# Rescheduling of constant copies, gate-weight loads and the last residual tile across the attention phase and the first feed-forward groups

A Trainium2 kernel in Tile, reviewed for correctness before it was run.

## The reference

~~~python
import math
import jax
import jax.numpy as jnp
from jax import lax
import numpy as np
D_MODEL = 1024
BATCH = 1
SEQ = 2048
DEPTH = 1
DEC_BATCH = 8
DEC_SEQ = 8
PAST_LEN = 4096
PAGE_SIZE = 128
HEAD_DIM = 64
ATT_HEADS = (D_MODEL // 2) // HEAD_DIM
ATT_KV_HEADS = ATT_HEADS // 4
ATT_GROUP = ATT_HEADS // ATT_KV_HEADS
WINDOW = 128
ATT_BLOCK = WINDOW
ROPE_THETA = 10000.0
GLA_HEADS = 4
GLA_DK = (D_MODEL // 4) // GLA_HEADS
GLA_DV = (D_MODEL // 2) // GLA_HEADS
GLA_RANK = 16
GLA_GATE_TEMP = 16.0
GLA_CHUNK = 16
D_FF = 4 * D_MODEL
ATT_WIDTH = ATT_HEADS * HEAD_DIM
KV_WIDTH = ATT_KV_HEADS * HEAD_DIM
GLA_KW = GLA_HEADS * GLA_DK
GLA_VW = GLA_HEADS * GLA_DV
MIX_WIDTH = ATT_WIDTH + GLA_VW
IN_WIDTH = ATT_WIDTH + 2 * KV_WIDTH + 2 * GLA_KW + 2 * GLA_VW + GLA_RANK
EPS = 1e-6
kernel_name = "hymba_swa_sink_gla_sandwich_step"
def rms_norm(x, g):
    xf = x.astype(jnp.float32)
    y = xf * lax.rsqrt(jnp.mean(xf * xf, axis=-1, keepdims=True) + EPS)
    return (y * g.astype(jnp.float32)).astype(x.dtype)
def rope(x, pos):
    half = HEAD_DIM // 2
    inv = ROPE_THETA ** (-jnp.arange(half, dtype=jnp.float32) / half)
    ang = pos.astype(jnp.float32)[:, None] * inv[None, :]
    cos = jnp.cos(ang)[:, None, :]
    sin = jnp.sin(ang)[:, None, :]
    xf = x.astype(jnp.float32)
    x1, x2 = xf[..., :half], xf[..., half:]
    return jnp.concatenate([x1 * cos - x2 * sin, x2 * cos + x1 * sin], axis=-1).astype(x.dtype)
def sink_softmax(scores, mask, sink):
    scores = jnp.where(mask, scores, -jnp.inf)
    m = jnp.maximum(jnp.max(scores, axis=-1, keepdims=True), sink)
    p = jnp.exp(scores - m)
    return p / (jnp.sum(p, axis=-1, keepdims=True) + jnp.exp(sink - m))
def swa_banded(q, k, v, sinks):
    B, T = q.shape[:2]
    L = ATT_BLOCK
    nb = T // L
    qb = q.reshape(B, nb, L, ATT_KV_HEADS, ATT_GROUP, HEAD_DIM)
    kb = k.reshape(B, nb, L, ATT_KV_HEADS, HEAD_DIM)
    vb = v.reshape(B, nb, L, ATT_KV_HEADS, HEAD_DIM)
    kk = jnp.concatenate([jnp.concatenate([jnp.zeros_like(kb[:, :1]), kb[:, :-1]], 1), kb], 2)
    vv = jnp.concatenate([jnp.concatenate([jnp.zeros_like(vb[:, :1]), vb[:, :-1]], 1), vb], 2)
    scores = jnp.einsum('bnqhgd,bnkhd->bnhgqk', qb, kk,
                        preferred_element_type=jnp.float32) * (HEAD_DIM ** -0.5)
    qi = jnp.arange(L)[:, None] + L
    ki = jnp.arange(2 * L)[None, :]
    rel = qi - ki
    band = (rel >= 0) & (rel < WINDOW)
    blk_ok = (jnp.arange(nb)[:, None] > 0) | (jnp.arange(2 * L)[None, :] >= L)
    mask = (band[None] & blk_ok[:, None, :])[None, :, None, None]
    sink = sinks.astype(jnp.float32).reshape(ATT_KV_HEADS, ATT_GROUP, 1, 1)
    p = sink_softmax(scores, mask, sink)
    out = jnp.einsum('bnhgqk,bnkhd->bnqhgd', p.astype(v.dtype), vv)
    return out.reshape(B, T, ATT_WIDTH)
def swa_window(q, k_all, v_all, sinks):
    B, T = q.shape[:2]
    qg = q.reshape(B, T, ATT_KV_HEADS, ATT_GROUP, HEAD_DIM)
    scores = jnp.einsum('bqhgd,bkhd->bhgqk', qg, k_all,
                        preferred_element_type=jnp.float32) * (HEAD_DIM ** -0.5)
    rel = (jnp.arange(T)[:, None] + WINDOW) - jnp.arange(WINDOW + T)[None, :]
    mask = (rel >= 0) & (rel < WINDOW)
    sink = sinks.astype(jnp.float32).reshape(ATT_KV_HEADS, ATT_GROUP, 1, 1)
    p = sink_softmax(scores, mask, sink)
    out = jnp.einsum('bhgqk,bkhd->bqhgd', p.astype(v_all.dtype), v_all)
    return out.reshape(B, T, ATT_WIDTH)
def gla_chunked(q, k, v, log_a, s0):
    B, T = q.shape[:2]
    C = math.gcd(T, GLA_CHUNK)
    n = T // C
    f32 = jnp.float32
    qc = q.astype(f32).reshape(B, n, C, GLA_HEADS, GLA_DK) * (GLA_DK ** -0.5)
    kc = k.astype(f32).reshape(B, n, C, GLA_HEADS, GLA_DK)
    vc = v.astype(f32).reshape(B, n, C, GLA_HEADS, GLA_DV)
    b = jnp.cumsum(log_a.reshape(B, n, C, GLA_HEADS, GLA_DK), axis=2)
    causal = jnp.tril(jnp.ones((C, C), dtype=bool))[:, :, None, None]
    diff = b[:, :, :, None] - b[:, :, None, :]
    k_rel = jnp.exp(jnp.where(causal, diff, -jnp.inf)) * kc[:, :, None]
    attn = jnp.einsum('bnthk,bntshk->bnhts', qc, k_rel)
    o_intra = jnp.einsum('bnhts,bnshv->bnthv', attn, vc)
    b_last = b[:, :, -1:]
    q_dec = qc * jnp.exp(b)
    k_dec = kc * jnp.exp(b_last - b)
    a_blk = jnp.exp(b_last[:, :, 0])
    def step(S, xs):
        qd, kd, vv, ab = xs
        o = jnp.einsum('bthk,bhkv->bthv', qd, S)
        S = ab[..., None] * S + jnp.einsum('bthk,bthv->bhkv', kd, vv)
        return S, o
    xs = (jnp.moveaxis(q_dec, 1, 0), jnp.moveaxis(k_dec, 1, 0),
          jnp.moveaxis(vc, 1, 0), jnp.moveaxis(a_blk, 1, 0))
    S, o_inter = lax.scan(step, s0, xs)
    o = o_intra + jnp.moveaxis(o_inter, 0, 1)
    return o.reshape(B, T, GLA_HEADS, GLA_DV), S
def hybrid_layer(x, pos, k_win, v_win, s0, w_in, w_gk2, b_gk, g_gla, sinks, w_out,
                 g_mix_pre, g_mix_post, g_ffn_pre, g_ffn_post, w_up, w_down):
    B, T, _ = x.shape
    h = rms_norm(x, g_mix_pre)
    proj = jnp.einsum('btd,de->bte', h, w_in)
    widths = (ATT_WIDTH, KV_WIDTH, KV_WIDTH, GLA_KW, GLA_KW, GLA_VW, GLA_VW, GLA_RANK)
    points, acc = [], 0
    for wdt in widths[:-1]:
        acc += wdt
        points.append(acc)
    q, k, v, gq, gk, gv, gr, glr = jnp.split(proj, points, axis=-1)
    q = rope(q.reshape(B, T, ATT_HEADS, HEAD_DIM), pos)
    k = rope(k.reshape(B, T, ATT_KV_HEADS, HEAD_DIM), pos)
    v = v.reshape(B, T, ATT_KV_HEADS, HEAD_DIM)
    if k_win is None:
        attn = swa_banded(q, k, v, sinks)
        k_all, v_all = k, v
    else:
        k_all = jnp.concatenate([k_win.astype(k.dtype), k], axis=1)
        v_all = jnp.concatenate([v_win.astype(v.dtype), v], axis=1)
        attn = swa_window(q, k_all, v_all, sinks)
    new_k = k_all[:, -WINDOW:]
    new_v = v_all[:, -WINDOW:]
    log_a = jax.nn.log_sigmoid(
        (jnp.einsum('btr,rk->btk', glr, w_gk2) + b_gk).astype(jnp.float32)) / GLA_GATE_TEMP
    if s0 is None:
        s_init = jnp.zeros((B, GLA_HEADS, GLA_DK, GLA_DV), jnp.float32)
    else:
        s_init = s0.astype(jnp.float32)
    o, s_new = gla_chunked(gq.reshape(B, T, GLA_HEADS, GLA_DK), gk.reshape(B, T, GLA_HEADS, GLA_DK),
                           gv.reshape(B, T, GLA_HEADS, GLA_DV),
                           log_a.reshape(B, T, GLA_HEADS, GLA_DK), s_init)
    o = rms_norm(o, g_gla) * jax.nn.silu(gr.astype(jnp.float32)).reshape(B, T, GLA_HEADS, GLA_DV)
    gla_out = o.reshape(B, T, GLA_VW).astype(x.dtype)
    mix = jnp.einsum('bte,ed->btd', jnp.concatenate([attn.astype(x.dtype), gla_out], axis=-1), w_out)
    x = x + rms_norm(mix, g_mix_post)
    h = rms_norm(x, g_ffn_pre)
    u = jax.nn.relu(jnp.einsum('btd,df->btf', h, w_up))
    f = jnp.einsum('btf,fd->btd', u * u, w_down)
    x = x + rms_norm(f, g_ffn_post)
    return x, new_k, new_v, s_new.astype(x.dtype)
def setup_inputs(seed: int = 0) -> dict:
    key = jax.random.key(seed)
    ks = jax.random.split(key, 20)
    nrm = jax.random.normal
    f32 = jnp.float32
    return {
        "x_prompt": nrm(ks[0], (BATCH, SEQ, D_MODEL), f32),
        "x_sample": nrm(ks[1], (DEC_BATCH, DEC_SEQ, D_MODEL), f32),
        "cache_k": nrm(ks[2], (DEPTH, DEC_BATCH, WINDOW, ATT_KV_HEADS, HEAD_DIM), f32),
        "cache_v": nrm(ks[3], (DEPTH, DEC_BATCH, WINDOW, ATT_KV_HEADS, HEAD_DIM), f32),
        "state_gla": nrm(ks[4], (DEPTH, DEC_BATCH, GLA_HEADS, GLA_DK, GLA_DV), f32),
        "w_in": nrm(ks[5], (DEPTH, D_MODEL, IN_WIDTH), f32) * D_MODEL ** -0.5,
        "w_gk2": nrm(ks[6], (DEPTH, GLA_RANK, GLA_KW), f32) * GLA_RANK ** -0.5,
        "b_gk": 0.02 * nrm(ks[7], (DEPTH, GLA_KW), f32),
        "g_gla": 1.0 + 0.05 * nrm(ks[8], (DEPTH, GLA_DV), f32),
        "sinks": 0.5 * nrm(ks[9], (DEPTH, ATT_HEADS), f32),
        "w_out": nrm(ks[10], (DEPTH, MIX_WIDTH, D_MODEL), f32) * MIX_WIDTH ** -0.5,
        "g_mix_pre": 1.0 + 0.05 * nrm(ks[11], (DEPTH, D_MODEL), f32),
        "g_mix_post": 1.0 + 0.05 * nrm(ks[12], (DEPTH, D_MODEL), f32),
        "g_ffn_pre": 1.0 + 0.05 * nrm(ks[13], (DEPTH, D_MODEL), f32),
        "g_ffn_post": 1.0 + 0.05 * nrm(ks[14], (DEPTH, D_MODEL), f32),
        "w_up": nrm(ks[15], (DEPTH, D_MODEL, D_FF), f32) * D_MODEL ** -0.5,
        "w_down": nrm(ks[16], (DEPTH, D_FF, D_MODEL), f32) * D_FF ** -0.5,
    }
def reference(x_prompt, x_sample, cache_k, cache_v, state_gla, w_in, w_gk2, b_gk, g_gla, sinks,
              w_out, g_mix_pre, g_mix_post, g_ffn_pre, g_ffn_post, w_up, w_down):
    pos_p = jnp.arange(x_prompt.shape[1], dtype=jnp.int32)
    pos_s = PAST_LEN + jnp.arange(x_sample.shape[1], dtype=jnp.int32)
    yp, ys = x_prompt, x_sample
    kp, vp, sp, ksm, vsm, ssm = [], [], [], [], [], []
    for l in range(DEPTH):
        lw = (w_in[l], w_gk2[l], b_gk[l], g_gla[l], sinks[l], w_out[l],
              g_mix_pre[l], g_mix_post[l], g_ffn_pre[l], g_ffn_post[l], w_up[l], w_down[l])
        yp, k1, v1, s1 = hybrid_layer(yp, pos_p, None, None, None, *lw)
        ys, k2, v2, s2 = hybrid_layer(ys, pos_s, cache_k[l], cache_v[l], state_gla[l], *lw)
        kp.append(k1); vp.append(v1); sp.append(s1)
        ksm.append(k2); vsm.append(v2); ssm.append(s2)
    return (yp, ys, jnp.stack(kp), jnp.stack(vp), jnp.stack(sp),
            jnp.stack(ksm), jnp.stack(vsm), jnp.stack(ssm))
_drawn_inputs = setup_inputs
def setup_inputs(seed=0):
    import zlib
    import numpy as np
    out = dict(_drawn_inputs(seed))
    spreads = {}
    factors = {'b_gk': 6.329, 'sinks': 8.0}
    for name, (base, spread) in spreads.items():
        noise = np.random.default_rng([zlib.crc32(name.encode()), seed]).standard_normal(out[name].shape)
        drawn = base * np.exp(spread * noise) if base else spread * noise
        out[name] = jnp.asarray(drawn.astype(out[name].dtype))
    for name, factor in factors.items():
        out[name] = (out[name] * factor).astype(out[name].dtype)
    return out
~~~

## The kernel before

This version passed the check below.

Parts that the change does not touch are left out, as marked.

~~~python
from collections import deque
from contextlib import ExitStack
from itertools import chain, cycle, islice
import numpy as np
import concourse.bass as bass
import concourse.tile as tile
from concourse import mybir
from concourse.masks import make_identity
from concourse._compat import with_exitstack
F32 = mybir.dt.float32
F32R = mybir.dt.float32r
U8 = mybir.dt.uint8
AF = mybir.ActivationFunctionType
ALU = mybir.AluOpType
AX = mybir.AxisListType
PSUM = bass.MemoryType.PSUM
DRAM = bass.MemoryType.DRAM
P = 128
D = 1024
KT = D // P
T = 2048
NB = T // P
DB, DT = 8, 8
NS = DB * DT
W = 128
HD = 64
PAST = 4096
DFF = 4096
EPS = 1e-6
NTOK = T + NS
NTILE = NB + 1
A_W = 768
A_N = 384
G_W = 1552
G_AT = (0, 384, 768, 1152, 1552)
G_PAD = (384, 384, 384, 416)
LEVELS = (1, 2, 4, 8, 16, 32, 64)
NL = len(LEVELS)
S_LEVELS = (4, 2, 1)
SL = len(S_LEVELS)
FC = 256
NFC = DFF // FC
NSB = 2
BT = 512
NG = NSB * NFC
UP_ORDER, UP_FIRST = (1, 5, 7, 0, 6, 3, 8, 2, 9, 4), (1, 0, 2, 8, 5, 7, 9, 6, 3, 4)
DOWN_ORDER = (6, 1, 5, 7, 2, 3, 4)
H_EARLY, H_LATE = (1, 2), (3, 5, 7, 6, 4)
H_NEXT = {(1, 0): 1, (1, 8): 5, (1, 2): 7, (1, 4): 6, (2, 1): 3, (2, 5): 2}
SUM_AT = sorted([(g, 1) for g in range(2, NG) if not NFC - 3 < g < NFC + 2] + [(g, 4) for g in range(19, 30, 2)])
G_EARLY, G_LATE = (3, 0), (1, 2)
A_FILL = ((11, 2, 0), (10, 0, 2), (10, 0, 0), (12, 1, 0))
A_LEAD, A_SPLIT, A_PL_FIRST = 14, (2, 1, 0, 0), ()
A_PLAN = [(name, (int(at[0]), at[1])) for name, at in dict(
    first="1B", hi1="3B", x1="1B", lo1="0A", x0="0C", rest="3A", lo0="3A", junk="2A", turn="1A", rstd="1A", vl="3B"
).items()]
G_FIRST = (0, 1)
G_NEXT = (NB, *range(2, NB))
G_ORDER = (3, 0, 1, 2)
G_FILL, G_GM = (38, 14, 13), 9
G_LAST = 32
S_WAIT = (2, 3, 6)
WO_PARTS = ((), (0, 1, 2), (3, 4, 5), (6, 7))
B_ORDER = (*(j + b for j in range(4) for b in (0, 4)), NB, *(j + b for j in range(4) for b in (8, 12)))
def _level_tables(n, seg, levels):
# ... lines 66 to 69 left out
    for b in levels:
        start = t // (2 * b) * (2 * b)
        right = (t % (2 * b)) >= b
        cols.append(np.where(right, (k >= start + b) & (k <= t), (k > t) & (k < start + b)))
        mask = ((k // (2 * b)) == (t // (2 * b))) & ((k % (2 * b)) < b)
        masks.append(mask[:, right[0]])
    cols.append(same & (k <= t))
    suffix = same & (k > t)
    return (
# ... lines 79 to 82 left out
def _constants():
    f32 = np.float32
    inv = (10000.0 ** (-np.arange(HD // 2) / (HD // 2))).astype(f32)
    pos = np.concatenate([np.arange(T), PAST + np.tile(np.arange(DT), DB), np.zeros(NTILE * P - NTOK)])
# ... lines 87 to 91 left out
    amask = np.where(np.concatenate([s > q, s <= q], 1), f32(0), f32(1e38)).astype(f32)
    _, suf, msk = _level_tables(P, P, LEVELS)
    slev, ssuf, smsk = _level_tables(NS, DT, S_LEVELS)
    b4, j, t = np.unravel_index(np.arange(P), (4, 4, DT))
    smask = np.full((P, 2, W + NS), f32(-1e38), f32)
    for c in range(2):
        for r in range(P):
            smask[r, c, :W][np.arange(W) > t[r]] = 0
            b = c * 4 + b4[r]
            smask[r, c, W + b * DT : W + b * DT + t[r] + 1] = 0
    onehot = (np.arange(NS)[:, None] // DT == np.arange(DB)[None, :]).astype(f32)
    rest = [msk.reshape(P, -1), slev, ssuf, smsk.reshape(NS, -1), onehot]
    rest = np.concatenate([np.pad(a, ((0, P - len(a)), (0, 0))) for a in rest], 1)
    sel = (np.arange(4)[:, None] == j[None, :]).astype(f32)
    return {
        "c_sel": sel,
        "c_rope": rope,
        "c_amask": amask,
        "c_suf": suf,
        "c_rest": rest,
        "c_smask": smask,
# ... lines 113 to 115 left out
class InOrder:
    def __init__(self, tc, engine):
        self.tc, self.engine, self.last = tc, engine, None
    def __getattr__(self, name):
        call = getattr(self.engine, name)
        def queued(*a, **k):
            ins = call(*a, **k)
            if self.last is not None:
                how = mybir.DependencyInfo(mybir.DependencyClass.NoSync, mybir.DependencyReason.DATA)
                self.tc.add_manual_dep(ins.ins, self.last, how, reason="in order")
            self.last = ins.ins.name
            return ins
        return queued
@with_exitstack
def hybrid_step_kernel(ctx: ExitStack, tc: tile.TileContext, I, O):
# ... lines 131 to 140 left out
    def rows(i):
        return min(P, NTOK - i * P)
    def x_rows(i):
        return xp[i * P : (i + 1) * P, :] if i < NB else xs
# ... lines 145 to 147 left out
    def open_pool(name, side="left"):
        return tc.alloc_tile_pool(name=name, bufs=1, side=side, reuse_waits="tile")
    def bank(shape, kind, name):
        return ps.tile(shape, F32, tag=kind, name=name, bufs=1 if kind in "de" else 2)
    turns = {"aabb": 2, "cdce": 0, "cc": 0}
    def next_bank(kinds, name):
        turns[kinds] += 1
        return bank([P, 512], kinds[(turns[kinds] - 1) % len(kinds)], name)
    ps = ctx.enter_context(tc.tile_pool(name="ps", bufs=1, space=PSUM))
    cpool = ctx.enter_context(tc.tile_pool(name="cpool", bufs=1))
    dpool = ctx.enter_context(tc.tile_pool(name="dpool", bufs=1, space=DRAM))
    mix_d = [dpool.tile([P, KT, rows(i)], F32, name=f"mix_d{i}") for i in range(NTILE)]
    xt_d = [dpool.tile([P, 2, KT, rows(i)], F32, name=f"xt_d{i}") for i in range(NTILE)]
    h_d = [dpool.tile([P, 7, KT // 2, BT], F32, name=f"h_d{sb}") for sb in range(NSB)]
    s_d = [[dpool.tile([P, 7, BT], F32, name=f"s_d{sb}_{fc}") for fc in range(NFC)] for sb in range(NSB)]
    t_d = [dpool.tile([P, 4, 512], F32, name=f"t_d{fc}") for fc in range(NFC)]
    sm_d = dpool.tile([P, NFC, 2, 2 * NS], F32, name="sm_d")
    new_d = {name: dpool.tile([NS, P], F32, name=f"new_{name}") for name in "kv"}
    x1_d = [dpool.tile([rows(i), D], F32, name=f"x1_d{i}") for i in range(NTILE)]
    ident = cpool.tile([P, P], F32, name="ident")
    make_identity(nc, ident)
    half = cpool.tile([P, 1], F32, name="half")
    nc.vector.memset(half, -0.5)
    rstd_all = cpool.tile([P, NTILE], F32, name="rstd_all")
    def bcast(pool, src, n, name):
        t = pool.tile([P, n], F32, name=name)
        nc.sync.dma_start(t, src.partition_broadcast(P))
        return t
    def rsqrt_mean(pool, out, ssq, n, m, c=1, vector=nc.vector):
        v = pool.tile([P, c], F32, tag="rs_v", name="rs_v", bufs=4)
# ... lines 178 to 180 left out
    def folded(out, p_, scalar=nc.scalar, vector=nc.vector):
        scalar.activation(out, p_[NS:], AF.Copy)
        vector.tensor_tensor(out, out, p_[:NS], op=ALU.add)
        return out
    def split_copy(hi, lo, src, vector=nc.vector):
        nc.scalar.activation(hi, src, AF.Copy)
        vector.tensor_tensor(lo, src, f32(hi), op=ALU.subtract)
# ... lines 188 to 191 left out
    def load_raw(stg, k, c0, n, name, tag="w_raw", bufs=2):
        raw = stg.tile([P, n], F32, tag=tag, name=f"{name}_raw{k}", bufs=bufs)
        nc.sync.dma_start(raw, w_in[k * P : (k + 1) * P, c0 : c0 + n])
        return raw
    def three(ps, lh, ll, rh, rl, first, last, engine=nc.tensor):
        engine.matmul(ps, lh, rh, start=first, stop=False)
        engine.matmul(ps, lh, rl, start=False, stop=False)
        engine.matmul(ps, ll, rh, start=False, stop=last)
    gcol = cpool.tile([P, KT], F32, name="gcol")
# ... lines 201 to 205 left out
    def open_gw(chunks):
        p_ = open_pool(f"g_w{chunks[0]}", "right")
        for c in chunks:
            gw[c] = (p_, *(p_.tile([P, KT, G_PAD[c]], F32R, tag=f"w{c}{u}", name=f"wg{c}_{u}") for u in range(2)))
        return p_
    def load_gw(c, k, *stage):
        return c, k, load_raw(sp, k, A_W + G_AT[c], g_width(c), f"wg{c}", *stage)
    def split_gw(c, k, raw):
# ... lines 214 to 221 left out
    edge.tile([P, 64], F32, name="edge")
    ends = [edge.tile([P, 8], F32, tag=f"ssq{u}", name=f"ssq{u}") for u in range(2)]
    w_pools = [open_gw(G_EARLY[::-1])]
    wa_pool = open_pool("wa", "right")
    wh = wa_pool.tile([P, KT, A_W], F32R, name="wa_hi")
    wl = wa_pool.tile([P, KT, A_W], F32R, name="wa_lo")
# ... lines 228 to 230 left out
    sp.tile([P, 8], F32, name="a_edge")
# ... lines 232 to 235 left out
    def load_x(i):
        xs_in[i] = x = sp.tile([P, D], F32, tag="x", name=f"x_{i}", bufs=2)
        nc.sync.dma_start(x[: rows(i)], x_rows(i))
        ropes[i] = sp.tile([P, 2, HD], F32, tag="rope", name=f"rope_{i}", bufs=4)
        nc.sync.dma_start(ropes[i], I["c_rope"][i])
    def x_parts(i):
        return [sp.tile([P, KT, P], F32R, tag=t, name=f"{t}_{i}", bufs=2) for t in ("xh", "xl")]
# ... lines 243 to 255 left out
    def x_norm(i):
# ... lines 257 to 259 left out
        junk = sp.tile([P, D], mybir.dt.bfloat16, tag="kc", name=f"junk_{i}", bufs=1)
        ssq = sp.tile([P, 1], F32, tag="ssq", name=f"ssq_{i}", bufs=2)
# ... lines 262 to 267 left out
    def project(i, c, kind="a", wide=0):
# ... lines 269 to 274 left out
        for k, u in order:
# ... lines 276 to 279 left out
            yield
    def scaled(out, i, src):
        ac.activation(out, src, AF.Copy, scale=rstd_all[: rows(i), i : i + 1])
    def take_first(i):
        n = rows(i)
        qks[i] = sp.tile([P, 10, HD], F32, tag="qk", name=f"qk_{i}", bufs=2)
        scaled(qks[i].rearrange("p h d -> p (h d)")[:n, :A_N], i, proj.pop((i, 0))[:n, :A_N])
    def take_rest(i):
# ... lines 288 to 292 left out
        if i == NB:
            vals[i] = vn = sp.tile([NS, P], F32, tag="vv", name="vn", bufs=4)
            scaled(vn, i, vps)
            return lambda: None
        vals[i] = vv = sp.tile([P, 2, 2, HD], F32R, tag="vv", name=f"vv_{i}", bufs=4)
# ... lines 298 to 300 left out
        if i == NB - 1:
            vo = sp.tile([P, P], F32, tag="kc", name="vo", bufs=1)
# ... lines 303 to 306 left out
    def rotate(i, engine=nc.gpsimd):
        n = rows(i)
        qk, rope = qks.pop(i), ropes.pop(i)
        tb = sp.tile([P, 10, HD], F32, tag="tb", name=f"tb_{i}", bufs=1)
# ... lines 311 to 320 left out
        rots[i] = rot = sp.tile([P, 5, 2, HD], F32, tag="rot", name=f"rot_{i}", bufs=1)
# ... lines 322 to 330 left out
    def heads_T(i):
# ... lines 332 to 342 left out
        if i == NB:
            qs = sp.tile([P, DB, 4, DT], F32, tag="tb", name="qs", bufs=1)
            ac.activation(qs, pq[:, :, :NS].rearrange("p j (b t) -> p b j t", b=DB), AF.Copy, scale=0.125)
            kns = sp.tile([P, NS], F32, name="kns")
# ... lines 347 to 349 left out
        qs = [sp.tile([P, 4, P], F32R, tag=t, name=f"{t}_{i}", bufs=2) for t in ("qh", "ql")]
        ks = sp.tile([P, 2, 2, P], F32R, tag="kh", name=f"kh_{i}", bufs=2)
        kl = sp.tile([P, 2, 2, P], F32R, tag="kl", name=f"kl_{i}", bufs=2)
# ... lines 353 to 379 left out
    def unit(i, r, jj, mo):
# ... lines 381 to 385 left out
        s = sp.tile([P, 2, nk + 1], F32, tag="s", name=f"s_{u_}", bufs=3)
# ... lines 387 to 396 left out
        m = sp.tile([P, 2], F32, tag="m", name=f"m_{u_}", bufs=3)
# ... lines 398 to 403 left out
        den = sp.tile([P, 2], F32, tag="den", name=f"den_{u_}", bufs=3)
# ... lines 405 to 418 left out
        ph = sp.tile([P, nkt, 2 * P], F32R, tag="ph", name=f"ph_{u_}", bufs=2)
        pl = sp.tile([P, nkt, 2 * P], F32R, tag="pl", name=f"pl_{u_}", bufs=2)
# ... lines 421 to 436 left out
        else:
# ... lines 438 to 442 left out
            rest = sp.tile([P, 2 * P], F32, tag="spc", name=f"rest_{u_}", bufs=2)
# ... lines 444 to 449 left out
    def sample_unit(c, r, cached, kcs, mo):
# ... lines 451 to 453 left out
        if r == 0:
# ... lines 455 to 457 left out
            kcs[c] = sp.tile([P, 4, P], F32, tag="kc", name=f"kc_{c}", bufs=1)
# ... lines 459 to 468 left out
        s = sp.tile([P, W + NS], F32, tag="ss", name=f"ss_{r}_{c}", bufs=2)
        m = sp.tile([P, 1], F32, tag="sm", name=f"sm_{r}_{c}", bufs=2)
# ... lines 471 to 474 left out
        neg = sp.tile([P, 1], F32, tag="sneg", name=f"sneg_{r}_{c}", bufs=2)
        dv.tensor_scalar(neg, m, -1.0, None, op0=ALU.mult)
        es = sp.tile([P, 1], F32, tag="ses", name=f"ses_{r}_{c}", bufs=2)
        den = sp.tile([P, 1], F32, tag="sden", name=f"sden_{r}_{c}", bufs=2)
# ... lines 479 to 489 left out
        pc = sp.tile([P, 2, P], F32, tag="spc", name=f"spc_{r}_{c}", bufs=2)
# ... lines 491 to 512 left out
    def projecting(i, xT, chunks, act=nc.scalar):
        n = rows(i)
        for c in chunks:
# ... lines 516 to 518 left out
            for k in range(KT):
                for u, (x, w) in enumerate(products):
                    te.matmul(
                        p_[:, : g_width(c)], x[:, k, :], w[:, k, : g_width(c)],
                        start=k + u == 0, stop=k == KT - 1 and u == len(products) - 1,
                    )
                    yield
            if i not in gps:
                gps[i] = gp_pool.tile([P, G_W], F32, tag="gp", name=f"gp_{i}", bufs=2)
            out = gps[i][:n, G_AT[c] : G_AT[c + 1]]
            if i == NB:
                act.activation(out, p_[:NS, : g_width(c)], AF.Copy, scale=rstd_all[:n, i : i + 1])
                second = (s_sg, s_dec[:NS].rearrange("p g l t -> p (g l t)"))[c % 2][:, : g_width(c)]
                act.activation(second, p_[NS:, : g_width(c)], AF.Copy)
# ... lines 533 to 535 left out
            else:
                act.activation(out, p_[:, : g_width(c)], AF.Copy, scale=rstd_all[:n, i : i + 1])
            projected.add((i, c))
    def load_cache(name, c):
        t = sp.tile([P, 4, P], F32, tag=f"cache_{name}", name=f"c{name}_{c}", bufs=1)
        nc.sync.dma_start(t, I[f"cache_{name}"][0, c * 4 : c * 4 + 4].rearrange("b w h d -> w b (h d)"))
        return t
    def load_consts():
        raw = [gp_pool.tile([P, G_W], F32, tag="gp", name=f"c_raw{u}", bufs=2) for u in range(2)]
        nc.sync.dma_start(raw[0][:, :P], I["c_suf"])
        nc.sync.dma_start(raw[1][:, : I["c_rest"].shape[1]], I["c_rest"])
        suf = kp.tile([P, P], F32R, name="c_suf")
        nc.vector.tensor_copy(suf, raw[0][:, :P])
        at = [0]
        def part(n, shape, dtype):
            t = kp.tile([n, *shape], dtype, name=f"c_{at[0]}")
            w = int(np.prod(shape))
            src = raw[1][:n, at[0] : at[0] + w]
            nc.vector.tensor_copy(t.rearrange("p a b -> p (a b)") if len(shape) > 1 else t, src)
            at[0] += w
            return t
        msk = part(P, [NL, P // 2], U8)
        slev = part(NS, [(SL + 1) * NS], F32R)
        ssuf = part(NS, [NS], F32R)
        smsk = part(NS, [SL, NS // 2], U8)
        onehot = part(NS, [DB], F32)
        dmsk = kp.tile([P, P], U8, name="dmsk")
        nc.vector.tensor_copy(dmsk, ident)
        wgk = kp.tile([17, 256], F32, name="wgk")
        nc.sync.dma_start(wgk[:16], I["w_gk2"][0])
        nc.sync.dma_start(wgk[16:17], I["b_gk"])
        ggla = bcast(kp, I["g_gla"][0], P, "ggla")
        return wgk, suf, msk, slev, ssuf, smsk, dmsk, onehot, ggla
    amask = sp.tile([P, 2 * P], F32, name="amask")
    smask = sp.tile([P, 2, W + NS], F32, name="smask")
    sinkp = sp.tile([P, 2], F32, name="sinkp")
    def run(products, n=None):
        deque(products if n is None else islice(products, n), 0)
    def start():
        nonlocal sink
        raws = {}
        def raw(c, k):
            tag, bufs = stages[(c * KT + k) % len(stages)]
            raws[c, k] = load_raw(sp, k, c * A_N, A_N, f"wa{c}", tag, bufs)
        def split(c, k):
# ... lines 581 to 594 left out
        norms = []
        first = [project(i, 0, wide=4) for i in range(2)]
        second = [project(i, 1, "b") for i in range(2)]
        split_x(0, 0, "c")
# ... lines 599 to 601 left out
        for k in range(2, 4):
            split(0, k)
        run(first[0], 12)
        split_x(1, 0, "d")
        split_x(1, 1, "e")
        run(first[1], 12)
        for k in range(4, KT):
            split(0, k)
# ... lines 610 to 621 left out
        sel = sp.tile([4, P], F32, tag="kc", name="sel", bufs=1)
        nc.sync.dma_start(sel, I["c_sel"])
        sinkj = sp.tile([4, 2], F32, name="sinkj")
# ... lines 625 to 650 left out
        ac.activation(sinkp, pj, AF.Copy)
        run(fill, A_LEAD)
    def split_some(n):
        for _ in range(min(n, len(weights))):
            c, k, raw, stage = weights.popleft()
            split_gw(c, k, raw)
            if stage and late:
                weights.append((*load_gw(*late.popleft(), *stage), stage))
    early, late = (deque((c, k) for c in cs for k in range(KT)) for cs in (G_EARLY, G_LATE))
    weights = deque()
    fill = chain.from_iterable(project(i, c) for i in range(2, NTILE) for c in range(2))
    sink = None
    start()
    kcs, cached = {}, {}
    def units():
        for i in range(NB):
            mo = sp.tile([P, 4, P], F32, tag="mo", name=f"mo_{i}", bufs=2)
            for u in range(4):
                yield unit(i, u // 2, u % 2, mo)
        mo = sp.tile([P, 4, NS], F32, tag="mo", name="mo_s", bufs=2)
# ... lines 671 to 678 left out
    for i in range(NB):
        if i + 4 < NTILE:
            load_x(i + 4)
        if i == NB - 1:
            wa_pool.release()
            w_pools.append(open_gw(G_LATE[::-1]))
            for n in range(4):
                stage = ("w_raw", 2) if n % 2 else ("x", 2)
                weights.append((*load_gw(*late.popleft(), *stage), stage))
        elif i >= 3:
            for _ in range(min(2, len(early))):
                weights.append((*load_gw(*early.popleft()), None))
        store()
        if i == 4:
            wgk, suf, msk, slev, ssuf, smsk, dmsk, onehot, ggla = load_consts()
        if i == NB - 4:
            nc.sync.dma_start(smask, I["c_smask"])
            cached.update({(name, 0): load_cache(name, 0) for name in "kv"})
        if i >= NB - 2:
            t = i - NB + 2
            gxTs[t] = load_T(t, [sp.tile([P, KT, P], F32R, tag=x, name=f"g{x}_{t}", bufs=2) for x in ("xh", "xl")])
            fill = chain(fill, projecting(t, gxTs[t], G_EARLY, ac))
        new = i + 3 < NTILE
        todo["turn"] = lambda: run(rotate(i + 1))
        if i + 2 < NTILE:
            todo["first"] = lambda: take_first(i + 2)
            todo["rest"] = lambda: todo.update(vl=take_rest(i + 2))
        if new:
# ... lines 707 to 711 left out
        for u in range(4):
            for unit_ in (behind, now) if u in A_PL_FIRST else (now, behind):
                next(unit_, None)
            next(now)
            do(u, "A")
            later = next(queue)
            next(later)
            run(fill, A_FILL[u][0])
            next(behind, None)
            next(behind, None)
            run(fill, A_FILL[u][1])
            if u < 2 and new:
                hi, todo[f"x{u}"] = x_half(i + 3, u)
                hi()
            elif u == 2:
                todo.update(heads_T(i + 1))
            do(u, "X")
            run(fill, A_FILL[u][2])
            next(now)
            next(behind, None)
            next(ahead)
            next(now)
            do(u, "B")
            split_some(A_SPLIT[u] if i < NB - 1 else 1)
            next(now)
            do(u, "C")
            behind, now, ahead = now, ahead, later
    for left in todo.values():
# ... lines 740 to 742 left out
    for n in range(4):
# ... lines 744 to 746 left out
        if n == 0:
            cached["k", 1] = load_cache("k", 1)
        run(fill, 10)
        next(now)
        next(behind)
# ... lines 752 to 754 left out
        if later:
            next(later)
        run(fill, 13)
        next(now)
        next(behind, None)
# ... lines 760 to 764 left out
    next(behind)
    run(fill, 8)
    run(behind)
    store()
    run(fill)
    for name in "kv":
        win = O[f"{name}_win_sample"][0].rearrange("b w h d -> b w (h d)")
# ... lines 772 to 775 left out
    sp.tile([P, 112], F32, name="g_edge")
    def places(name, shape, n=1, kind=F32):
        return cycle([sp.tile(shape, kind, name=f"{name}{u}") for u in range(n)])
    S = [sp.tile([P, 2, 2 * P], F32, name=f"S{u}") for u in range(2)]
    glrT = [sp.tile([32, P], F32, name=f"glrT{u}") for u in range(2)]
    AT = sp.tile([P, 4, P], F32, name="AT")
    kds = places("kd", [P, 256], 2)
    ogs, mos = places("og", [P, 4, P]), places("mo", [P, 4, P])
    XK = sp.tile([P, 2, NL, P], F32, name="XK")
    XQ = sp.tile([P, 2, NL, 2, P // 2], F32, name="XQ")
# ... lines 786 to 791 left out
    def x_place(name, shape=(P, KT, P), kind=F32R):
        return [sp.tile(list(shape), kind, tag=f"gx{u}", name=f"gx{u}_{name}", bufs=2) for u in range(2)]
    x_first = x_place(G_NEXT[0])
    gp_s = sp.tile([P, G_W], F32, name="gp_s")
    s0_place = sp.tile([P, DB, P], F32, name="s0")
    s_dec = sp.tile([P, 2, SL + 1, NS], F32, name="s_dec")
    s_kd = sp.tile([NS, 256], F32, name="s_kd")
    s_xk = sp.tile([P, 2, SL, NS], F32, name="s_xk")
    s_xq = sp.tile([P, 2, SL, 2, NS // 2], F32, name="s_xq")
    s_qd = sp.tile([P, 2, 2, NS], F32, name="s_qd")
    s_at = sp.tile([NS, 4, NS], F32, name="s_at")
    s_oT = sp.tile([P, 4, NS], F32, name="s_oT")
    s_qk = sp.tile([P, 2, 2, NS], F32, name="s_qk")
    s_sg = sp.tile([NS, 512], F32, name="s_sg")
    s_kx = sp.tile([NS, 2, P], F32, name="s_kx")
# ... lines 807 to 882 left out
    def put_diagonal(i, at, gp, n):
        pr = next(prs)
        nc.vector.scalar_tensor_tensor(pr[:n], gp[:n, 0:256], 0.125, gp[:n, 256:512], op0=ALU.mult, op1=ALU.mult)
        dg = sp.tile([P, 4], F32, tag="dg", name=f"dg_{i}", bufs=2)
# ... lines 887 to 890 left out
    def finish_out(i, og_src, sg, n, kind):
        ssq = sp.tile([P, 4], F32, tag="ossq", name=f"ossq_{i}", bufs=2)
        junk = sp.tile([P, P], mybir.dt.bfloat16, tag="ojunk", name=f"ojunk_{i}", bufs=1)
        for h in range(4):
            nc.scalar.activation(junk[:n], og_src(h), AF.Square, accum_out=ssq[:n, h : h + 1])
        rs = sp.tile([P, 4], F32, tag="ors", name=f"ors_{i}", bufs=2)
# ... lines 897 to 1092 left out
    def load_mix(i, lo=None, hi=None):
# ... lines 1094 to 1102 left out
        m = p_.tile([P, 3, KT, P], F32R, tag=f"w{c}{(B_ORDER.index(i) + 1) % 2}", name=f"mt_{i}")
# ... lines 1104 to 1137 left out
    def load_wo(ks, c):
        parts = [gw[c][0].tile([P, 3, D], F32R, tag=f"w{c}{u}", name=f"wo{u}_{c}") for u in range(2)]
# ... lines 1140 to 1233 left out
    H = {}
    def h_place(sb, p):
        H[p] = [h_pools[p].tile([P, KT // 2, BT], F32R, tag=f"h{p}{u}", name=f"H{p}{u}_{sb}", bufs=1) for u in range(2)]
# ... lines 1237 to 1243 left out
    U, R = {}, {}
    open_pools(U, ("raw", "xs", "ah", "al", "bh", "bl", "st1", "t"), "u")
    xsT = U["xs"].tile([P, KT, 2 * NS], F32R, tag="x", name="xsT", bufs=1)
    open_pools(U, ("s13h", "s13l"), "u")
    open_pools(R, ("x",), "o")
    def t_place(half, shape, name):
        return U["t"].tile(shape, F32, tag=f"t{half}", name=name, bufs=1)
    def sums_place(sb, j):
        sums[sb, j] = U["st1"].tile([P, 7, KT // 2, P], F32, tag="st", name=f"ht_{sb}_{j}", bufs=1)
# ... lines 1253 to 1257 left out
    def load_x(i, sync=nc.sync):
        if i == B_ORDER[-1]:
            x = s_first[:, 4:6].rearrange("p a t -> p (a t)")
            return x, sync.dma_start(x, x_rows(i))
        x = R["x"].tile([P, D], F32, tag="x", name=f"bx_{i}", bufs=2)
        return x, sync.dma_start(x[: rows(i)], x_rows(i))
    res_x = {}
    for i in B_ORDER[:2]:
        res_x[i], loaded = load_x(i)
    sy = InOrder(tc, nc.sync)
    def residual(i, banks, scalar=nc.scalar, vector=nc.vector, tensor=nc.tensor, sync=nc.sync, kinds=None):
        n = rows(i)
        at, pair = B_ORDER.index(i), i in B_ORDER[-2:]
        x = res_x.pop(i, None) or load_x(i)[0]
        ssq = ends[at % 2]
        if i == B_ORDER[-1]:
            x1 = s_second[:, 4:6].rearrange("p a t -> p (a t)")
        else:
            x1 = hs_pool.tile([P, D], F32, tag=f"h{at % 2}", name=f"x1_{i}", bufs=1)
# ... lines 1277 to 1281 left out
        if at > 1:
            mean_square(i, banks, junk, scalar, vector)
        rs = ssq[:, 3:5]
        yield
        for c in range(2):
            cc = slice(c * 512, (c + 1) * 512)
            vector.scalar_tensor_tensor(
                x1[:n, cc], banks[c][:n], rs[:n, 0:1], gpost[:n, cc], op0=ALU.mult, op1=ALU.mult
            )
        yield
        vector.tensor_tensor(x[:n], x1[:n], x[:n], op=ALU.add)
        sync.dma_start(x1_d[i], x[:n])
        scalar.activation(x1[:n], x[:n], AF.Square, accum_out=ssq[:n, 2:3])
        rsqrt_mean(edge, rs[:n, 1:2], ssq[:n, 2:3], n, D, vector=vector)
        yield
        vector.scalar_tensor_tensor(x1[:n], x[:n], rs[:n, 1:2], gpre[:n], op0=ALU.mult, op1=ALU.mult)
        yield
        sb, j, second = i // 8, i % 4, i % 8 >= 4
        q = slice(j * P, (j + 1) * P)
        if pair:
            sums[i] = t_place(0, [P, 2, BT], "ht_last") if second else s_second[:, 2:4]
            order = (1, 0) if second else (0, 1)
        elif i < NB and not second and i:
            sums_place(sb, j)
        for h in range(2):
# ... lines 1307 to 1312 left out
            for k in range(4):
                tensor.transpose(pt[:, k, :n], x1[:n, (h * 4 + k) * P : (h * 4 + k + 1) * P], ident[:n, :n])
            if i == NB:
                split_copy(xsT[:, kk, :NS], xsT[:, kk, NS:], pt[:, :, :NS], vector)
# ... lines 1317 to 1360 left out
    def load_up(g):
# ... lines 1362 to 1364 left out
        raws[g] = [
            (hs_pool if other else U["raw"]).tile(
# ... lines 1367 to 1370 left out
        for c, raw in enumerate(raws[g]):
            sy.dma_start(raw, src[:, 4 * c : 4 * c + 4])
    def split_by(scalar, vector, hi, lo, src):
        scalar.activation(hi, src, AF.Copy)
        vector.tensor_tensor(lo, src, f32(hi), op=ALU.subtract)
    def split_up(g, which, scalar=ac, vector=dv):
        w = P if g >= NFC and not which else FC
        halves_[g, which] = parts = [
            U["ab"[which] + "hl"[u]].tile([P, KT // 2, w], F32R, tag="w", name=f"w{which}{u}_{g}", bufs=1) for u in range(2)
# ... lines 1380 to 1383 left out
    def sums_13(g):
        (a11, a21), (a12, a22) = quarters(g)
        sums[g] = t = U["t13"].tile([P, KT // 2, 2, P], F32, tag="t", name=f"t13_{g}", bufs=1)
# ... lines 1387 to 1393 left out
    def split_sums(g, n):
        halves_[g, n] = parts = [
            U[f"s{n}{'hl'[u]}"].tile([P, KT // 2, 2, P], F32R, tag="s", name=f"s{n}{u}_{g}", bufs=1) for u in range(2)
# ... lines 1397 to 1399 left out
    for n, i in enumerate(B_ORDER[3:-1], 1):
        early.append((i, out_proj(i)))
        run(residual(*early.pop(0), kinds="de" if n == 1 else None))
        if n == len(B_ORDER) - 5:
# ... lines 1404 to 1407 left out
            halves_[0, 13] = [
                U[f"s13{u}"].tile([P, KT // 2, 2, P], F32R, tag="s", name=f"s13{u}_0", bufs=1) for u in "hl"
# ... lines 1410 to 1440 left out
    s_first, s_second = (U[f"st{u}"].tile([P, 7, BT], F32, tag="st", name=f"st_{u}", bufs=1) for u in range(2))
# ... lines 1442 to 1448 left out
    fold = cpool.tile([P, NS], F32, name="fold")
# ... lines 1450 to 1465 left out
    def sum_down(g, at):
# ... lines 1467 to 1474 left out
        if k + 2 < len(SUM_AT) and SUM_AT[k + 2][0] // NFC == g // NFC:
            load_down(k + 2)
    def squared(t, src=None):
        ac.activation(t, t if src is None else src, AF.Relu)
        ac.activation(t, t, AF.Square)
    kept, later = [], []
    def up(g, before):
        sb, fc = divmod(g, NFC)
        s = U[f"st{g % 2}"].tile([P, 7, BT], F32, tag="st", name=f"st_{g}", bufs=1) if g > 1 else (s_first, s_second)[g]
        first, more = g == 0, g + 1 < NG
        X, Z, Y, V = (bank([P, BT], kind, f"u{kind}_{g}") for kind in ("ab"[first], "c", "ba"[first], "de"[g % 2]))
        sam = bank([P, BT], "b", f"sam_{fc}") if sb == 0 else None
        for p in UP_FIRST if g < 2 else UP_ORDER:
            if 0 < p < 8:
# ... lines 1489 to 1496 left out
                if g == NFC - 1 and p > 1:
                    fetch_h(1, p)
            elif sb == 0 and p < 9:
                sample_up(fc, p // 8, sam)
            if p == 1:
                if g != NFC:
                    next(before, None)
                if g > 1:
                    split_up(g, 1)
                    if g + 2 < NG:
                        load_up(g + 2)
                    if g != NFC:
                        deque(before, 0)
                if g != NFC + 1:
                    ac.activation(s[:, 1], X, AF.Copy)
                if first:
                    split_h(7)
                elif g == 1:
                    split_sums(1, 13)
                    sums_24(1)
                    sample_features(*later.pop())
                    run(res, 1)
                    split_sums(1, 24)
                elif more:
                    sums_13(g + 1)
                sum_down(g, 1)
                if g == NFC - 3:
                    pairs = load_pair()
                    next(pairs)
                if not more:
                    down_fetch(0)
                    down_fetch(1)
                    down_fetch(2)
            elif p == 5:
                if g != NFC + 1:
                    ac.activation(s[:, 3], Z, AF.Copy)
                if first:
                    split_h(3)
                elif g == 1:
                    deque(before, 0)
            elif p == 7:
                if g == NFC + 1:
                    ac.activation(s[:, 1], X, AF.Copy)
                    ac.activation(s[:, 3], Z, AF.Copy)
                    for k in range(2):
                        load_down(k + first_sums)
                dv.tensor_tensor(s[:, 3], s[:, 3], V, op=ALU.add)
                if first or g == NFC:
                    split_h(4)
                if g == NFC:
                    deque(before, 0)
                if more and not first:
                    if g == 1:
                        sums_13(2)
                    split_sums(g + 1, 13)
            elif p == 0 and first:
                run(res_11)
                load_up(1)
                run(res, 1)
            elif p == 0 and more and g > 1:
                split_up(g + 1, 0)
            elif p == 6:
                dv.tensor_tensor(s[:, 1], s[:, 1], Y, op=ALU.add)
                if g < 2:
                    split_up(g + 1, 0)
                dv.tensor_tensor(s[:, 3], s[:, 3], s[:, 1], op=ALU.add)
                squared(s[:, 3])
                if more and not first:
                    sums_24(g + 1)
                if g == 1:
                    run(res, 1)
            elif p == 3:
                dv.tensor_tensor(s[:, 6], s[:, 1], Z, op=ALU.add)
                if sb or g < 2:
                    if more and not first:
                        split_sums(g + 1, 24)
                    squared(s[:, 6])
                if first:
                    split_up(1, 1)
                elif g == 1:
                    for k in range(2):
                        load_down(k)
                elif g == NFC - 3:
                    next(pairs)
            elif p == 8 and sb == 0:
                both = U["sam"].tile([P, FC], F32, tag="sam", name=f"both_{fc}", bufs=1)
                ac.activation(both, sam[:, :FC], AF.Copy)
                if first:
                    run(res, 1)
                elif g > 1:
                    split_sums(g + 1, 24)
                    squared(s[:, 6])
            elif p == 2:
                squared(s[:, 0], X)
                if g == 1:
                    load_up(3)
                    run(res, 1)
                if first:
                    halves_[0, 24] = [
                        U[f"s24{u}"].tile([P, KT // 2, 2, P], F32R, tag="s", name=f"s24{u}_0", bufs=1) for u in "hl"
                    ]
                    (_, _), (a12, a22) = quarters(0)
                    for n, src in enumerate((a22, a12)):
                        split_by(ac, dv, *(t[:, :, n] for t in halves_[0, 24]), src)
                    load_up(2)
                    split_h(6)
            elif p == 9 and sb == 0:
                for u in range(2):
                    te.matmul(sam[:, FC + u * NS : FC + (u + 1) * NS], both[:, u * P : (u + 1) * P], fold, start=True, stop=True)
            if (g - NFC + 2, p) in H_NEXT:
                split_h(H_NEXT[g - NFC + 2, p], 1 if (g, p) == (NFC - 1, 0) else None)
            if not more and p in (3, 2):
                down_split(p == 2)
        if first:
            sums_13(1)
        def rows_summed():
# ... lines 1613 to 1618 left out
        sum_down(g, 4)
        if first:
            later.append((fc, sam))
        elif sb == 0:
            sample_features(fc, sam)
        if g == NFC - 2:
            fetch_h(1, 1, True)
        def end():
# ... lines 1627 to 1631 left out
            dv.tensor_tensor(s[:, 2], s[:, 1], s[:, 5], op=ALU.subtract)
            if more:
                sy.dma_start(s_d[sb][fc], s)
            else:
# ... lines 1636 to 1644 left out
    def sample_features(fc, sam):
        sq = U["sam"].tile([P, 2, NS], F32, tag="samq", name=f"samq_{fc}", bufs=1)
        parts = U["sam"].tile([P, 2, 2 * NS], F32R, tag="samp", name=f"samp_{fc}", bufs=1)
# ... lines 1648 to 1654 left out
    def down_place(n, which):
# ... lines 1656 to 1661 left out
        t = pool.tile([P, 2, BT], F32R, tag=tag, name=f"o{'st'[which]}_{n}", bufs=1)
        return t[:, 0], t[:, 1]
    def down_fetch(n):
# ... lines 1665 to 1669 left out
        if p in (1, 2, 3):
            raw_parts[n][1] = Dp["tr"].tile([P, BT], F32, tag="r", name=f"rt_{n}", bufs=4)
# ... lines 1672 to 1697 left out
    def squares(i, src, dd, out):
        junk = Dp["j"].tile([P, D], mybir.dt.bfloat16, tag="junk", name=f"fjunk_{i}_{dd.start}", bufs=1)
# ... lines 1700 to 1702 left out
    def load_x1(i):
        if i >= 12 and i < NB:
            x1s[i] = Dp["lx"].tile([P, D], F32, tag=f"lx{i % 4}", name=f"lx1_{i}", bufs=1)
        else:
            x1s[i] = Dp["x1"].tile([P, D], F32, tag="x1", name=f"fx1_{i}", bufs=6)
        sy.dma_start(x1s[i][: rows(i)], x1_d[i])
    def finish(i, fi):
        n = rows(i)
        ssq = Dp["n"].tile([P, 1], F32, tag="fssq", name=f"fssq_{i}", bufs=2)
        squares(i, fi[:n], slice(0, D), ssq[:n])
        rs = Dp["n"].tile([P, 1], F32, tag="frs", name=f"frs_{i}", bufs=2)
# ... lines 1714 to 1721 left out
    def prepare_last(i, j, fi):
        x1 = x1s.pop(i)
        ssq = Dp["n"].tile([P, 4], F32, tag="lssq", name=f"lssq_{i}", bufs=4)
        squares(i, fi[:, two], two, ssq[:, 1:2])
        fg = Dp["fa"].tile([P, D], F32, tag=f"f{j}", name=f"lfg_{i}", bufs=1)
# ... lines 1727 to 1740 left out
    def load_sample(u, k):
        half, q = divmod(k, 4)
        if q == 0:
            smp[half] = Dp["smp"].tile([P, NFC // 2, 2 * NS], F32R, tag=f"smp{half}", name=f"smp_{u}_{half}", bufs=1)
        sy.dma_start(f32(smp[half][:, 2 * q : 2 * q + 2]), sm_d[:, 2 * k : 2 * k + 2, u])
    def gather(sb, p, j, f, p_):
        a, b = sb * 8 + j, sb * 8 + 4 + j
        for i, at, home in ((a, 1, "fa"), (b, 6, "fb")):
            if p == at:
                f[i] = Dp[home].tile([P, D], F32, tag=f"f{j}", name=f"f_{i}", bufs=1)
# ... lines 1751 to 1775 left out
    def gather_sample(p, f, p_):
        if p == 1:
            f[NB] = Dp["fs"].tile([P, D], F32, name="fs")
# ... lines 1779 to 1784 left out
        if p == 3:
            fs = Dp["fs"].tile([NS, D], F32, name="fs_fold")
# ... lines 1787 to 1804 left out
    for n, (sb, p, fc) in enumerate(units):
# ... lines 1806 to 1833 left out
        elif n == 24:
            gpost = Dp["g"].tile([P, D], F32, name="gfpost")
# ... lines 1836 to 1874 left out
_INS = ["x_prompt", "x_sample", "cache_k", "cache_v", "state_gla", "w_in", "w_gk2", "b_gk", "g_gla", "sinks",
        "w_out", "g_mix_pre", "g_mix_post", "g_ffn_pre", "g_ffn_post", "w_up", "w_down"]
_OUTS = [
# ... lines 1878 to 1886 left out
def kernel(**inputs):
# ... lines 1888 to 1892 left out
    for name, a in {**given, **_constants()}.items():
        arrays[f"in_{name}"] = a
        ins[name] = nc.dram_tensor(f"in_{name}", a.shape, mybir.dt.from_np(a.dtype), kind="ExternalInput").ap()
    for name, shape in _OUTS:
        outs[name] = nc.dram_tensor(f"out_{name}", shape, F32, kind="ExternalOutput").ap()
# ... lines 1898 to 1902 left out
~~~

## The change

The change takes work off busy engine queues. The constant-table copies after `load_consts` are queued and issued one at a time behind the in-order Vector stream, and each pair of early gate weights is loaded just after the previous pair has been split. For the last residual tile the mean of squares moves to ScalarE, and an extra `yield` lets its steps spread over more slots of `up(0)` and `up(1)`. At group `NFC` the next weight split is moved earlier, to the slot of product 7.

~~~diff
--- before.py
+++ after.py
@@ -49,9 +49,9 @@
 H_NEXT = {(1, 0): 1, (1, 8): 5, (1, 2): 7, (1, 4): 6, (2, 1): 3, (2, 5): 2}
 SUM_AT = sorted([(g, 1) for g in range(2, NG) if not NFC - 3 < g < NFC + 2] + [(g, 4) for g in range(19, 30, 2)])
 G_EARLY, G_LATE = (3, 0), (1, 2)
 A_FILL = ((11, 2, 0), (10, 0, 2), (10, 0, 0), (12, 1, 0))
-A_LEAD, A_SPLIT, A_PL_FIRST = 14, (2, 1, 0, 0), ()
+A_LEAD, A_SPLIT, A_PL_FIRST = 14, (2, 0, 0, 0), ()
 A_PLAN = [(name, (int(at[0]), at[1])) for name, at in dict(
     first="1B", hi1="3B", x1="1B", lo1="0A", x0="0C", rest="3A", lo0="3A", junk="2A", turn="1A", rstd="1A", vl="3B"
 ).items()]
 G_FIRST = (0, 1)
@@ -122,9 +122,9 @@
             ins = call(*a, **k)
             if self.last is not None:
                 how = mybir.DependencyInfo(mybir.DependencyClass.NoSync, mybir.DependencyReason.DATA)
                 self.tc.add_manual_dep(ins.ins, self.last, how, reason="in order")
-            self.last = ins.ins.name
+            self.last, self.ins = ins.ins.name, ins.ins
             return ins
         return queued
 @with_exitstack
 def hybrid_step_kernel(ctx: ExitStack, tc: tile.TileContext, I, O):
@@ -544,29 +544,29 @@
         raw = [gp_pool.tile([P, G_W], F32, tag="gp", name=f"c_raw{u}", bufs=2) for u in range(2)]
         nc.sync.dma_start(raw[0][:, :P], I["c_suf"])
         nc.sync.dma_start(raw[1][:, : I["c_rest"].shape[1]], I["c_rest"])
         suf = kp.tile([P, P], F32R, name="c_suf")
-        nc.vector.tensor_copy(suf, raw[0][:, :P])
+        copies = deque([(suf, raw[0][:, :P])])
         at = [0]
         def part(n, shape, dtype):
             t = kp.tile([n, *shape], dtype, name=f"c_{at[0]}")
             w = int(np.prod(shape))
             src = raw[1][:n, at[0] : at[0] + w]
-            nc.vector.tensor_copy(t.rearrange("p a b -> p (a b)") if len(shape) > 1 else t, src)
+            copies.append((t.rearrange("p a b -> p (a b)") if len(shape) > 1 else t, src))
             at[0] += w
             return t
         msk = part(P, [NL, P // 2], U8)
         slev = part(NS, [(SL + 1) * NS], F32R)
         ssuf = part(NS, [NS], F32R)
         smsk = part(NS, [SL, NS // 2], U8)
         onehot = part(NS, [DB], F32)
         dmsk = kp.tile([P, P], U8, name="dmsk")
-        nc.vector.tensor_copy(dmsk, ident)
+        copies.append((dmsk, ident))
         wgk = kp.tile([17, 256], F32, name="wgk")
         nc.sync.dma_start(wgk[:16], I["w_gk2"][0])
         nc.sync.dma_start(wgk[16:17], I["b_gk"])
         ggla = bcast(kp, I["g_gla"][0], P, "ggla")
-        return wgk, suf, msk, slev, ssuf, smsk, dmsk, onehot, ggla
+        return copies, wgk, suf, msk, slev, ssuf, smsk, dmsk, onehot, ggla
     amask = sp.tile([P, 2 * P], F32, name="amask")
     smask = sp.tile([P, 2, W + NS], F32, name="smask")
     sinkp = sp.tile([P, 2], F32, name="sinkp")
     def run(products, n=None):
@@ -684,14 +684,11 @@
             w_pools.append(open_gw(G_LATE[::-1]))
             for n in range(4):
                 stage = ("w_raw", 2) if n % 2 else ("x", 2)
                 weights.append((*load_gw(*late.popleft(), *stage), stage))
-        elif i >= 3:
-            for _ in range(min(2, len(early))):
-                weights.append((*load_gw(*early.popleft()), None))
         store()
         if i == 4:
-            wgk, suf, msk, slev, ssuf, smsk, dmsk, onehot, ggla = load_consts()
+            copies, wgk, suf, msk, slev, ssuf, smsk, dmsk, onehot, ggla = load_consts()
         if i == NB - 4:
             nc.sync.dma_start(smask, I["c_smask"])
             cached.update({(name, 0): load_cache(name, 0) for name in "kv"})
         if i >= NB - 2:
@@ -732,8 +729,14 @@
             next(ahead)
             next(now)
             do(u, "B")
             split_some(A_SPLIT[u] if i < NB - 1 else 1)
+            if u == 0 and 3 <= i < NB - 1:
+                for _ in range(min(2, len(early))):
+                    weights.append((*load_gw(*early.popleft()), None))
+            if i > 4 and u % 2 and copies:
+                with tc.issue_after(dv.ins):
+                    nc.vector.tensor_copy(*copies.popleft())
             next(now)
             do(u, "C")
             behind, now, ahead = now, ahead, later
     for left in todo.values():
@@ -1290,10 +1293,16 @@
             )
         yield
         vector.tensor_tensor(x[:n], x1[:n], x[:n], op=ALU.add)
         sync.dma_start(x1_d[i], x[:n])
+        if i == B_ORDER[-1]:
+            yield
         scalar.activation(x1[:n], x[:n], AF.Square, accum_out=ssq[:n, 2:3])
-        rsqrt_mean(edge, rs[:n, 1:2], ssq[:n, 2:3], n, D, vector=vector)
+        if i == B_ORDER[-1]:
+            scalar.activation(ssq[:n, 5:6], ssq[:n, 2:3], AF.Copy, scale=1.0 / D, bias=EPS)
+            nc.gpsimd.tensor_tensor(rs[:n, 1:2], ssq[:n, 5:6], half[:n], op=ALU.pow)
+        else:
+            rsqrt_mean(edge, rs[:n, 1:2], ssq[:n, 2:3], n, D, vector=vector)
         yield
         vector.scalar_tensor_tensor(x1[:n], x[:n], rs[:n, 1:2], gpre[:n], op0=ALU.mult, op1=ALU.mult)
         yield
         sb, j, second = i // 8, i % 4, i % 8 >= 4
@@ -1533,8 +1542,9 @@
                 if first:
                     split_h(3)
                 elif g == 1:
                     deque(before, 0)
+                    run(res, 1)
             elif p == 7:
                 if g == NFC + 1:
                     ac.activation(s[:, 1], X, AF.Copy)
                     ac.activation(s[:, 3], Z, AF.Copy)
@@ -1543,8 +1553,9 @@
                 dv.tensor_tensor(s[:, 3], s[:, 3], V, op=ALU.add)
                 if first or g == NFC:
                     split_h(4)
                 if g == NFC:
+                    split_up(g + 1, 0)
                     deque(before, 0)
                 if more and not first:
                     if g == 1:
                         sums_13(2)
@@ -1552,9 +1563,9 @@
             elif p == 0 and first:
                 run(res_11)
                 load_up(1)
                 run(res, 1)
-            elif p == 0 and more and g > 1:
+            elif p == 0 and more and g > 1 and g != NFC:
                 split_up(g + 1, 0)
             elif p == 6:
                 dv.tensor_tensor(s[:, 1], s[:, 1], Y, op=ALU.add)
                 if g < 2:
@@ -1580,18 +1591,17 @@
                     next(pairs)
             elif p == 8 and sb == 0:
                 both = U["sam"].tile([P, FC], F32, tag="sam", name=f"both_{fc}", bufs=1)
                 ac.activation(both, sam[:, :FC], AF.Copy)
-                if first:
+                if g < 2:
                     run(res, 1)
-                elif g > 1:
+                else:
                     split_sums(g + 1, 24)
                     squared(s[:, 6])
             elif p == 2:
                 squared(s[:, 0], X)
                 if g == 1:
                     load_up(3)
-                    run(res, 1)
                 if first:
                     halves_[0, 24] = [
                         U[f"s24{u}"].tile([P, KT // 2, 2, P], F32R, tag="s", name=f"s24{u}_0", bufs=1) for u in "hl"
                     ]
~~~

## The check

The check is the build for the chip, then a run in the instruction-level simulator with its race detector on. The run must end, and the outputs must be finite and agree with the reference within bounds. The ways it can end:

A. it passes
B. a data race: two accesses to the same memory (SBUF, PSUM or DRAM) that nothing orders, a PSUM bank conflict among them
C. a semaphore race: a wait that different increments can meet, or an increment or clear that is not ordered with a wait and can change what the wait sees
D. deadlock or hang: instructions wait on each other for ever, whether the build finds the cycle, the simulator stops, or the run times out
E. NaN or inf turns up in an output or on the way
F. wrong values: finite, but they differ from the reference by more than the check allows
G. a read of memory that was never written or still holds another tile's data, or an access out of bounds
H. the build refuses the kernel: no space, an operand or instruction that the hardware rules do not allow, or a check of the builder such as low-precision accumulation
I. the chip stops the program with an error

## The review, before the run

**Gate weights, safe.** `early` holds 2 × 8 = 16 entries. The new block loads two per trip for i = 3..10, after `split_some(A_SPLIT[u] ...)` has split the two older ones. The last pair is split at i = 11, u = 0, and `projecting(..., G_EARLY, ac)` starts at i = 14. At most two `w_raw` tiles are live, and `bufs=2`. `weights` is empty when trip 15 adds the late ones.

**Constant copies, safe.** There are seven: `suf`, five `part` tables and `dmsk`. They drain at u = 1 and 3 from i = 5, so the last is issued at i = 8, u = 1. The two `gp` raw tiles are then free well before `gps` takes that tag at i ≥ 14. `i > 4 and` protects `copies` from use before assignment. `dv.ins` exists by then, provided `dv` is an `InOrder`. The scheduling edge is only an order; the data dependences are still tracked.

**Last tile's rsqrt, safe.** `B_ORDER[-1]` is 15, so n = 128. `ssq` has 8 columns, and columns 2, 3:5 and 5 do not overlap here. An ACTIVATE computes func(scale·in + bias) (the Trainium skill, "ScalarE: Activation LUTs"), so the Copy gives ssq/D + EPS. The power −0.5 uses `half`, and every operand is in SBUF, which GpSimd can reach.

**`split_up(g + 1, 0)` at g = NFC, safe.** `UP_ORDER` is 1, 5, 7, 0, …, and slot 0 issues no matmul when sb = 1. The move from slot 0 to the end of slot 7 therefore passes no TensorE read of the old halves. `raws[17]` was loaded at g = 15.

**Residual 15, the doubtful place.** Its `x` is `s_first[:, 4:6]` and its `x1` is `s_second[:, 4:6]`. These are also rows 4 and 5 of the feature tiles of groups 0 and 1. Group 0's `end()` reads `s[:, 5]` in `dv.tensor_tensor(s[:, 2], s[:, 1], s[:, 5], ...)` and then stores all of `s`. Rows 4 and 5 must therefore be filled before that, over the bytes of `x`. For g = 1 the rest of `end()` runs at slot 5, in `deque(before, 0)`.

The visible generator had four yields, hence five segments:
- mean square
- scaling by `gpost`
- add, store, Square and rsqrt
- normalisation with `gpre`
- transposes

The old `up` had five `run(res, 1)` calls: g0 slots 0 and 8, then g1 slots 1, 2 and 6. In that pairing the normalisation, the last reader of `x`, ran at g1 slot 2. `UP_FIRST` is 1, 0, 2, 8, 5, 7, 9, 6, 3, 4, so slot 2 comes before slot 5.

There are now six segments and six calls: g0 slots 0 and 8, then g1 slots 1, 8, 5 and 6. Add and store fall at slot 1, Square and pow at slot 8, normalisation at slot 5 and transposes at slot 6. The slot 5 code is `deque(before, 0)` followed by `run(res, 1)`. In that pairing `vector.scalar_tensor_tensor(x1[:n], x[:n], rs[:n, 1:2], gpre[:n], ...)` reads `x` after group 0's sums have replaced it.

Both uses are slices of one tile. Tile orders them exactly as written, so there would be no race, no stale-slot refusal and no NaN. Tile 15 would send finite wrong activations into the feed-forward, and rows 1920–2047 of the prompt output would be wrong. The stored `x1_d` is safe, because its DMA is issued at slot 1.

The escape is in omitted lines. If `res` is advanced once before `up(0)` and the half loop has its own yield, the normalisation lands at slot 8. Slot 5 then only transposes `x1`, which is harmless. No shown line settles this. The exact match of visible segments and calls, before and after, favours the bad pairing.

**Least trust:** the order of `deque(before, 0)` and `run(res, 1)` in slot 5 of group 1.

A 0.42, B 0.01, C 0.01, D 0.03, E 0.01, F 0.47, G 0.02, H 0.03, I 0.00

Forecast: F

## The result

The version gave wrong values.

~~~text
output 0 (1, 2048, 1024): relative error 1.858e-01 (under 2e-2 is asked for); farthest at (0, 2028, 555): -4.623284816741943 for 1.8807017803192139
output 1 (8, 8, 1024): relative error 1.742e-06 (under 2e-2 is asked for); farthest at (5, 7, 453): 0.1505492925643921 for 0.15056586265563965
output 2 (1, 1, 128, 2, 64): relative error 4.006e-07 (under 2e-2 is asked for); farthest at (0, 0, 88, 1, 12): 3.2589778900146484 for 3.2589807510375977
output 3 (1, 1, 128, 2, 64): relative error 3.916e-07 (under 2e-2 is asked for); farthest at (0, 0, 39, 0, 5): -3.0345871448516846 for -3.0345897674560547
output 4 (1, 1, 4, 64, 128): relative error 2.422e-06 (under 2e-2 is asked for); farthest at (0, 0, 1, 47, 107): -13.666664123535156 for -13.666731834411621
output 5 (1, 8, 128, 2, 64): relative error 9.930e-08 (under 2e-2 is asked for); farthest at (0, 1, 123, 0, 28): 0.6023886203765869 for 0.6023862957954407
output 6 (1, 8, 128, 2, 64): relative error 9.885e-08 (under 2e-2 is asked for); farthest at (0, 3, 126, 0, 6): 3.218183994293213 for 3.2181811332702637
output 7 (1, 8, 4, 64, 128): relative error 1.656e-06 (under 2e-2 is asked for); farthest at (0, 4, 1, 28, 31): 8.428666114807129 for 8.428720474243164
~~~

## Why

**Where the error sits.** Only output 0 is wrong, and its farthest element is row 2028, which is in tile 15 (rows 1920–2047). Tile 15 is `B_ORDER[-1]`, the tile whose residual the change re-cuts. The caches, the GLA states and the sample output are right to about 1e-6. This speaks against the constant copies and the gate weights. A bad `split_up` at group `NFC` would touch products of `BT` = 512 tokens, four tiles at a time, and not one tile alone.

**The cause.** Tile 15 keeps `x` in `s_first[:, 4:6]`, rows 4 and 5 of group 0's feature tile. Group 0's `end()` needs those rows, since it stores all of `s` and reads row 5 (`dv.tensor_tensor(s[:, 2], s[:, 1], s[:, 5], op=ALU.subtract)`). It is drained in group 1 at slot 5 by `deque(before, 0)`.

Before the change, the visible generator had five segments and met five calls: group 0 slots 0 and 8, then group 1 slots 1, 2 and 6. `UP_FIRST` visits 1, 0, 2, 8, 5, 7, 9, 6, so the normalisation, the last reader of `x`, ran at slot 2, before the drain.

The added `if i == B_ORDER[-1]: yield` makes six segments. The calls in group 1 become slots 1, 8, 5 and 6:

- slot 1: add and store to `x1_d`
- slot 8: Square and pow
- slot 5: `deque(before, 0)`, then the added `run(res, 1)`, which normalises
- slot 6: transposes

So `vector.scalar_tensor_tensor(x1[:n], x[:n], rs[:n, 1:2], gpre[:n], ...)` multiplies group 0's feature rows instead of tile 15's residual. All accesses are slices of one tile, ordered as written, so neither the race detector nor the stale-slot check has anything to object to.

**The size fits (an estimate, not run).** Assume a norm-ratio error and a feed-forward input for tile 15 that is unrelated to the right one.

- For independent unit Gaussians, relu² has cross moment 1/4 and second moment 3/2, so the two `f` vectors correlate by 1/6.
- The squared error is 2 × 5/6 = 1.667. The output variance is about 3: `x`, normed mix and normed `f`.
- With one tile in sixteen wrong, √(1.667 / 3 / 16) = 0.186. The tool printed 1.858e-01.

This also suggests that the stored `x1_d` is right and that both rows were replaced.

**The new rsqrt is not the cause.** A positive wrong factor per row scales `f` by its square, and the final `rms_norm` removes that, up to `EPS` and rounding. A zero factor would leave `x1` alone, for about √(1 / 3 / 16) = 0.144.

**Repair.** No repair is shown. The smallest one is to put `run(res, 1)` before `deque(before, 0)` in the `elif g == 1` branch of slot 5 (not run). It should cure the fault, because the read of `x` then precedes the overwrite and Tile orders the overwrite behind it. Moving that call back to slot 2 and dropping the one at slot 5 would also do it (not run). The copy queue, the gate-load move, the pow and the `NFC` split need no change for this.

**Not settled.** The lines that write rows 4 and 5, the creation of `res`, the body of the half loop and the call that hands group 0's `end()` to `up(1)` as `before` are left out. That the overwrite falls inside the slot 5 drain is inferred: the earlier version read `x` after the first `next(before, None)` of group 1 and passed.

## On a chip

Yes, a chip would compute the same finite wrong rows. The instructions are correctly ordered, but in the wrong order, so the harm does not depend on timing or on the checker. This rests on the code; no chip run is shown.

## The review in hindsight

The forecast was right, in both letter and place. The deciding step was to number the residual's segments, pair them with the `run(res, 1)` calls in `UP_FIRST` order before and after the change, and compare the normalisation with `deque(before, 0)` at slot 5. It also named the affected rows, 1920–2047, and saw why no race or NaN would be reported.

It kept 0.42 for a pass because `res` might have been advanced once before `up(0)`, with a yield of its own in the half loop. The shown lines do leave that open, so the reserve was fair. One argument was missing from the rsqrt check: a positive per-row factor changes the output only through `EPS` and rounding, since `u * u` and the last `rms_norm` cancel it.

## What to carry to other kernels

When a generator gains a `yield`, number its segments and its `next`/`run` calls again and see in which slot each segment now falls. Where a scratch buffer borrows rows of another tile, find the last reader of the borrowed rows and the first writer of the owner, and check their order in code. The framework orders accesses as written, so a swap of the two can give finite wrong values with no complaint from the race detector. The rows that are wrong, and the size of the relative error, can show how many tiles were hit.
